# A change to a kernel

A Trainium2 kernel in Tile. Each change is traced through the code before it is run; then its result is given, and at the end why.

## The inputs

From the reference program:

~~~python
D_MODEL = 1024
BATCH = 1
SEQ = 256
DEPTH = 1
PLE_DIM = 256
HEAD_DIM = 64
D_MIX = D_MODEL
SB_HEADS = D_MIX // 2 // HEAD_DIM
RET_HEADS = D_MIX // 2 // HEAD_DIM
SB_WIDTH = SB_HEADS * HEAD_DIM
RET_WIDTH = RET_HEADS * HEAD_DIM
D_IN = 3 * SB_WIDTH + 4 * RET_WIDTH
Q_BLOCK = 128
RET_CHUNK = 128
ROPE_BASE = 10000.0
N_EXPERTS = 32
TOP_K = 4
D_EXPERT = D_MODEL
SWIGLU_LIMIT = 7.0
SWIGLU_ALPHA = 1.702
MOE_BLOCK = 128
EPS = 1e-6
DEPTH_2 = 2
CHUNK = 64
N_MIXERS = 2
N_LAYERS_A = (DEPTH_2 + 1) // 2
N_LAYERS_B = DEPTH_2 // 2
SGU_BLOCK = 128
SGU_WIDTH = 2 * D_MODEL
SGU_GROUPS = 16
SGU_GROUP_DIM = SGU_WIDTH // SGU_GROUPS
RWKV_HEAD_DIM = 64
RWKV_HEADS = D_MODEL // RWKV_HEAD_DIM
DECAY_LORA = 64
AAA_LORA = 64
MV_LORA = 32
GATE_LORA = 128
FFN_HIDDEN = 4 * D_MODEL
RMS_EPS = 1e-6
LN_EPS = 1e-5
GN_EPS = 64e-5
_drawn_inputs = setup_inputs
def setup_inputs(seed=0):
    out = dict(first_inputs(seed))
    for name, value in second_inputs(seed + 1).items():
        if name != "x":
            out[name + "_2"] = value
    return out
def setup_inputs(seed=0):
    import zlib
    import numpy as np
    out = dict(_drawn_inputs(seed))
    spreads = {}
    factors = {'sb_q_gain': 3.634,
     'sb_k_gain': 2.885,
     'b_up_gate': 5.627,
     'b_down': 6.476,
     'g_ple_norm': 8.0,
     'sgu_b_in_2': 6.988,
     'sgu_ln_g_2': 5.258,
     'sgu_ln_b_2': 8.0,
     'rwkv_w_lora_a_2': 8.0,
     'rwkv_w_lora_b_2': 8.0,
     'rwkv_a0_2': 7.311,
     'rwkv_k_k_2': 29.043,
     'rwkv_k_a_2': 5.419,
     'rwkv_ln_g_2': 6.317,
     'rwkv_ln_b_2': 28.106}
    for name, (base, spread) in spreads.items():
        noise = np.random.default_rng([zlib.crc32(name.encode()), seed]).standard_normal(out[name].shape)
        drawn = base * np.exp(spread * noise) if base else spread * noise
        out[name] = __import__('jax').numpy.asarray(drawn.astype(out[name].dtype))
    for name, factor in factors.items():
        out[name] = (out[name] * factor).astype(out[name].dtype)
    return out
~~~

## The kernel

This version passes the check below. Parts that the changes do not touch are left out, as marked.

~~~python
from contextlib import ExitStack
from itertools import chain
import numpy as np
import concourse.bass as bass
import concourse.tile as tile
from concourse import mybir
F32 = mybir.dt.float32
F32R = mybir.dt.float32r
BF16 = mybir.dt.bfloat16
I32 = mybir.dt.int32
U32 = mybir.dt.uint32
AF = mybir.ActivationFunctionType
ALU = mybir.AluOpType
AX = mybir.AxisListType
S = 256
D = 1024
KD = D // 128
NT = S // 128
EXP = 32
# ... lines 20 to 55 left out
def const_tables():
# ... lines 57 to 63 left out
    e = {
        "lt": lt,
        "sel": p[:, None] % 32 == np.arange(EXP)[None, :],
# ... lines 67 to 93 left out
    out, at = {}, 0
# ... lines 95 to 105 left out
class Net:
    def __init__(self, tc, ctx, a):
        self.tc, self.nc, self.ctx, self.a = tc, tc.nc, ctx, a
        self.const = ctx.enter_context(tc.tile_pool(name="const", bufs=1))
        self.wp = ctx.enter_context(tc.tile_pool(name="wp", bufs=RING))
        self.res = ctx.enter_context(tc.tile_pool(name="res", bufs=1))
        self.small = ctx.enter_context(tc.tile_pool(name="small", bufs=2))
        self.ps = ctx.enter_context(tc.tile_pool(name="ps", bufs=1, space=bass.MemoryType.PSUM))
        self.queue, self.live, self.slots, self.rooms = [], [], [], [[self.wp, RING, RING]]
        self.gp, self.grans, self.half, self.got, self.ahead = None, [], 0, [], None
    def stream(self, pieces):
        self.queue += pieces
        self.pump()
    def pump(self):
        while self.queue:
            if self.queue[0][0] == "end":
                self.live.append((*self.queue.pop(0), None))
                continue
            room = next((r for r in self.rooms if r[1]), None)
# ... lines 125 to 128 left out
            if kind == "slot":
                self.slots.append(t)
# ... lines 131 to 133 left out
            self.live.append((kind, v, room))
# ... lines 135 to 137 left out
    def extend(self, pool, n):
        self.rooms.append([pool, n, n])
# ... lines 140 to 142 left out
    def get(self):
        _, v, room = self.live.pop(0)
        self.got.append(room)
# ... lines 146 to 157 left out
    def split(self, src, pool, tag, bufs, engine=None):
# ... lines 159 to 170 left out
    def fill_one(self, engine=None):
# ... lines 172 to 177 left out
        self.grans.append(self.split(v, self.gp, "g", LOOK + 1, engine))
# ... lines 179 to 188 left out
    def granules(self, ctx, side="right"):
        if self.gp:
            return
        self.gp = ctx.enter_context(self.tc.tile_pool(name="gran", bufs=1, side=side))
# ... lines 193 to 196 left out
        ctx.callback(end)
    def mm3(self, out, stat, mov, first, last):
        mm = self.nc.tensor.matmul
        mm(out, stat[0], mov[0], start=first, stop=False)
        mm(out, stat[0], mov[1], start=False, stop=False)
        mm(out, stat[1], mov[0], start=False, stop=last)
    def bank(self, tag, bufs, shape=(128, 512)):
# ... lines 204 to 227 left out
        at, width = offsets([(name, v.shape[1]) for name, v in const_tables()[n].items()])
# ... lines 229 to 251 left out
        rs = self.small.tile([128, NT], F32, tag="rs", name="rs")
# ... lines 253 to 320 left out
    def chunk_T(self, x, after={}):
# ... lines 322 to 331 left out
    def chunk_W(self, x, finish, after={}):
# ... lines 333 to 346 left out
    def splitter(self, src, pool, bufs=3):
        return lambda k: self.split(src[:, k], pool, "xs", bufs)
# ... lines 349 to 359 left out
    def mixers(self, x, xs, room):
        with ExitStack() as ctx, ExitStack() as early:
            self.granules(ctx, "left")
            mr = ctx.enter_context(self.tc.tile_pool(name="mxr", bufs=1))
            mp = early.enter_context(self.tc.tile_pool(name="mx", bufs=1, side="right"))
            def done():
                early.close()
                self.extend(room.enter_context(self.tc.tile_pool(name="more", bufs=1, side="right")), MORE)
            self._mixers(x, xs, mp, mr, done)
    def rope_tables(self, mp):
        nc = self.nc
        pos_i = mp.tile([128, NT], I32, name="pos_i")
# ... lines 372 to 374 left out
        pos = mp.tile([128, NT], F32, name="pos")
        nc.vector.tensor_copy(pos, pos_i)
        tmp = mp.tile([128, 2, 2, NT, 32], F32, name="ang", tag="kT")
# ... lines 378 to 394 left out
        sc = mp.tile([128, 2, NT, 32], F32, name="sc")
        nc.scalar.activation(out=sc, in_=ang, func=AF.Sin)
        rope = {}
        for nm, gname in (("rq", "rq_gain"), ("rk", "rk_gain")):
            tab = mp.tile([128, 2, NT, 64], F32, name="rope" + nm)
# ... lines 400 to 408 left out
    def _mixers(self, x, xs, mp, mr, done):
# ... lines 410 to 413 left out
        z = mp.tile([128, H, 384], F32, name="z", tag="z")
        sp = mp.tile([128, H, 384], F32, name="sp", tag="sp")
        self.load_tables(1, mp)
        qT = xs.rearrange("p t (a s) -> p (t a) s", s=S).rearrange("p (m h) s -> p m h s", h=2)
        nc.gpsimd.memset(qT, 0.0)
        sbq = mp.tile([128, 1], F32, name="sbq")
# ... lines 420 to 437 left out
        def heads(nm):
            pp = psum[nm]
            raw = mp.tile([128, NT, H, HD], F32, name="raw", tag="raw", bufs=3)
            ss = self.small.tile([128, NT * H], F32, tag="ssh", name="ssh")
            for t in range(NT):
                sq = mp.tile([128, H, HD], F32, name="sq", tag="sq", bufs=3)
# ... lines 444 to 454 left out
            if nm[0] == "r":
                rot = mp.tile([128, NT, H, HD], F32, name="rot", tag="raw", bufs=3)
                tab = [rope[nm][:, i].unsqueeze(2).to_broadcast([128, NT, H, HD]) for i in range(2)]
                for t in range(NT):
                    tmp = mp.tile([128, H, HD], F32, name="tmp", tag="sq", bufs=3)
# ... lines 460 to 469 left out
        def heads_T(nm):
            raw = raws[nm]
            out = T[nm] = qT if nm[1] == "q" else mp.tile([128, 4, S], F32, name="kT", tag="kT")
# ... lines 473 to 486 left out
        def values(nm):
            v = V[nm] = mp.tile([128, NT, 576], F32, name=nm)
# ... lines 489 to 596 left out
        rope.update(self.rope_tables(mp))
        self.together((4, chunk("ak")), (4, heads("aq")))
        self.together((4, chunk("rq")), (6, chain(heads_T("aq"), heads("ak"))))
        self.together((4, chunk("rk")), (12, chain(heads_T("ak"), sb_scores())), (5, heads("rq")))
# ... lines 601 to 603 left out
        rsb = self.spread(rs_x, mp)
        self.together((2, values("rv")))
        self.together((4, gate(rsb)), (8, chain(sb_weights(0), sb_weights(4))))
        nc.scalar.activation(out=rgT, in_=rgT, func=AF.Silu)
        yb = mr.tile([128, NT, H, HD], F32, name="yb")
        scs = mp.tile([128, H, 384], F32, name="scs", tag="sp")
# ... lines 610 to 612 left out
        self.together((4, chain(ret_values(0), ret_values(1))))
        self.together((4, chain(sb_values(0), sb_values(2))), (6, chain(normed(0), normed(1))))
# ... lines 615 to 621 left out
        def finish(t, c, p):
# ... lines 623 to 625 left out
            nc.gpsimd.tensor_copy(xs[:, t, c * 512 : (c + 1) * 512], o)
        self.proj_T(get, KD, finish, then=lambda: self.turn_ahead(x))
    def route(self, x, mp, tp_):
# ... lines 629 to 638 left out
        rs = mp.tile([128, NT], F32, name="mrs")
        nc.vector.tensor_copy(rs, self.factors())
        lg = tp_.tile([128, NT, EXP], F32, name="lg")
        gates = mp.tile([128, NT, EXP], F32, name="gates")
        mask = tp_.tile([128, NT, EXP], F32, name="mask")
        mask16 = tp_.tile([128, NT, EXP], BF16, name="mask16")
        rank = mp.tile([128, NT, EXP], F32, name="rank")
# ... lines 646 to 679 left out
        yield rank, gates, rs
# ... lines 681 to 685 left out
        for t in range(NT):
            nc.vector.tensor_scalar(top[:, t, 0:4], top[:, t, 0:4], sums[:, t : t + 1], None, op0=ALU.mult)
            nc.vector.tensor_tensor(hot[:, t], hot[:, t], top[:, t, 0:4].unsqueeze(2).to_broadcast([128, 4, EXP]), op=ALU.mult)
            nc.vector.tensor_reduce(out=gates[:, t], in_=hot[:, t].rearrange("p j e -> p e j"), axis=AX.X, op=ALU.add)
        most = mp.tile([1, 1], F32, name="most")
        self.most = mp.tile([1, 1], I32, name="most_i")
        nc.vector.tensor_reduce(out=most, in_=p[0:1, 128 : 128 + EXP], axis=AX.X, op=ALU.max)
        nc.vector.tensor_copy(self.most, most)
        yield
    def down_biases(self, x, gates, pool):
        nc = self.nc
        gT = pool.tile([EXP, S], F32, name="gT")
        p = self.tp()
        for t in range(NT):
            nc.tensor.transpose(p[:EXP, t * 128 : (t + 1) * 128], gates[:, t], self.tab("ident"))
        nc.vector.tensor_copy(gT, p[:EXP, :S])
        yield
        for t in range(NT):
            for c in range(2):
                p = self.ms()
                nc.tensor.matmul(p, gT[:, t * 128 : (t + 1) * 128], self.bd[:, c * 512 : (c + 1) * 512], start=True, stop=True)
                o = x[:, t, c * 512 : (c + 1) * 512]
                nc.vector.tensor_tensor(o, o, p, op=ALU.add)
            yield
    def moe_consts(self, res):
        nc, a = self.nc, self.a
        self.load_tables(4, res)
        self.wr = res.tile([128, KD + 3, EXP], F32, name="wr")
        nc.gpsimd.memset(self.wr[:, KD:], 0.0)
        nc.gpsimd.dma_start(out=self.wr[:, :KD], in_=a["w_router"][0].rearrange("(k p) e -> p k e", p=128))
        self.lt16 = res.tile([128, 128], BF16, name="lt16")
        nc.gpsimd.tensor_copy(self.lt16, self.tab("lt"))
        self.ones16 = res.tile([128, 128], BF16, name="ones16")
        nc.gpsimd.memset(self.ones16, 1.0)
        self.sel16 = res.tile([96, EXP], BF16, name="sel16")
        nc.gpsimd.tensor_copy(self.sel16, self.tab("sel")[:96])
    def expert_biases(self, pool):
        nc, a = self.nc, self.a
        self.bu = pool.tile([EXP, 2 * D], F32, name="bu_f")
        nc.gpsimd.dma_start(out=self.bu, in_=a["b_up_gate"][0])
        self.bd = pool.tile([EXP, D], F32, name="bd")
        nc.gpsimd.dma_start(out=self.bd, in_=a["b_down"][0])
    def up_biases(self, pool, tmp):
        nc = self.nc
        self.bu16 = pool.tile([96, 2 * D], BF16, name="bu16")
        h = tmp.tile([EXP, 2 * D], BF16, name="bu_h")
        for j in range(3):
            nc.vector.tensor_copy(h, self.bu)
            nc.vector.tensor_copy(self.bu16[j * 32 : (j + 1) * 32], h)
            if j < 2:
                nc.vector.tensor_tensor(self.bu, self.bu, h, op=ALU.subtract)
    def onehot(self, slots, rs, engine=None):
        o = self.ma.tile([128, NT, 2, CAP], F32, name="oh", tag="oh")
        for i, (rank, e) in enumerate(slots):
            for t in range(NT):
                (engine or self.nc.gpsimd).tensor_scalar(
                    o[:, t, i], self.tab("iota"), rank[:, t, e : e + 1], rs[:, t : t + 1], op0=ALU.is_equal, op1=ALU.mult
                )
        return o.rearrange("p t i s -> p t (i s)")
    def gated_onehot(self, slots, gates, engine=None):
        g = self.ma.tile([128, NT, 2, CAP], F32, name="go", tag="go")
        for i, (rank, e) in enumerate(slots):
            for t in range(NT):
                (engine or self.nc.gpsimd).tensor_scalar(
                    g[:, t, i], self.tab("iota"), rank[:, t, e : e + 1], gates[:, t, e : e + 1], op0=ALU.is_equal, op1=ALU.mult
                )
        return g.rearrange("p t i s -> p t (i s)")
    def gather(self, o, xs, xeT):
        nc = self.nc
        for c in range(2):
            p = self.tp()
            for j in range(4):
                f0 = (4 * c + j) * 128
                for t in range(NT):
                    nc.tensor.matmul(p[:, j * 128 : (j + 1) * 128], xs[:, t, f0 : f0 + 128], o[:, t], start=t == 0, stop=t == NT - 1)
            g = self.col("g_ffn")[:, 4 * c : 4 * c + 4].unsqueeze(2).to_broadcast([128, 4, 128])
            nc.vector.tensor_tensor(xeT[:, 4 * c : 4 * c + 4], p.rearrange("p (j s) -> p j s", j=4), g, op=ALU.mult)
            yield
    def gate_T(self, go, goT):
        nc = self.nc
        p = self.tp()
        for t in range(NT):
            nc.tensor.transpose(p[:, t * 128 : (t + 1) * 128], go[:, t], self.tab("ident"))
        nc.scalar.activation(out=goT, in_=p[:, :S], func=AF.Copy)
# ... lines 770 to 776 stand in the diff
        for k in range(KD):
            w = next(pieces)
            for n, p in enumerate(banks):
                for i in range(2):
                    nc.tensor.matmul(
                        p[i * 64 : i * 64 + 64], xeT[:, k, i * CAP : (i + 1) * CAP], w[i][:, 0, n * 512 : (n + 1) * 512],
                        start=k == 0, stop=False,
                    )
            if k < KD - 1:
# ... lines 786 to 791 stand in the diff
                nc.tensor.matmul(
                    p[i * 64 : i * 64 + 64], sel[i].to_broadcast([96, CAP]), self.bu16[:, n * 512 : (n + 1) * 512], start=False, stop=True
                )
        h = self.mp.tile([128, D], F32, name="h", tag="h")
        for c in range(2):
            g = self.mp.tile([128, 512], F32, name="g", tag="g", bufs=2)
            l = self.mp.tile([128, 512], F32, name="l", tag="l", bufs=2)
            o = h[:, c * 512 : (c + 1) * 512]
            nc.vector.tensor_scalar(g, banks[c], 7.0, None, op0=ALU.min)
            nc.scalar.activation(out=o, in_=g, func=AF.Sigmoid, scale=1.702)
            nc.vector.tensor_scalar(l, banks[2 + c], 7.0, -7.0, op0=ALU.min, op1=ALU.max)
            nc.vector.scalar_tensor_tensor(l, l, 1.0, g, op0=ALU.add, op1=ALU.mult)
            nc.vector.tensor_tensor(o, l, o, op=ALU.mult)
        return h
    def down(self, h, pieces):
        nc = self.nc
        hT = self.mp.tile([128, KD, 128], F32, name="hT", tag="hT")
        for c in range(2):
            p = self.tp()
            for j in range(4):
                nc.tensor.transpose(p[:, j * 128 : (j + 1) * 128], h[:, c * 512 + j * 128 :][:, :128], self.tab("ident"))
            nc.vector.tensor_copy(hT[:, 4 * c : 4 * c + 4].rearrange("p j s -> p (j s)"), p)
        banks = [self.acc() for _ in range(2)]
        for k in range(0, KD, 2):
            w = next(pieces)
            for kk in range(2):
                for c, p in enumerate(banks):
                    for i in range(2):
                        nc.tensor.matmul(
                            p[i * 64 : i * 64 + 64], hT[:, k + kk, i * CAP : (i + 1) * CAP], w[i][:, kk, c * 512 : (c + 1) * 512],
                            start=k + kk == 0, stop=k + kk == KD - 1,
                        )
        next(pieces)
        y = self.mp.tile([128, D], F32, name="y", tag="y")
        for c, p in enumerate(banks):
            nc.scalar.activation(out=y[:, c * 512 : (c + 1) * 512], in_=p, func=AF.Copy)
        return y
    def combine(self, x, y, goT):
        nc = self.nc
        for c in range(2):
            for t in range(NT):
                p = self.ms()
                nc.tensor.matmul(p, goT[:, t * 128 : (t + 1) * 128], y[:, c * 512 : (c + 1) * 512], start=True, stop=True)
                o = x[:, t, c * 512 : (c + 1) * 512]
                nc.vector.tensor_tensor(o, o, p, op=ALU.add)
                yield
    def moe(self, x, xs, room, opened, aside={}):
        nc, tc, a = self.nc, self.tc, self.a
        with ExitStack() as ctx:
            self.extend(room.enter_context(tc.tile_pool(name="rest", bufs=1, side="right")), REST)
            m1 = ctx.enter_context(tc.tile_pool(name="moe1", bufs=1))
            self.ma = ctx.enter_context(tc.tile_pool(name="moea", bufs=1))
            pair = lambda e: [(rank, e), (rank, e + 1)]
            with tc.tile_pool(name="moe0", bufs=1) as m0:
                steps = self.route(x, m1, m0)
                rank, gates, rs = next(steps)
                xeT, goT = self.slot_tiles()
# ... lines 849 to 868 stand in the diff
                        between.append(steps)
                else:
                    for _ in more:
                        pass
                    self.overflow(x, xs, rank, gates, rs)
                    (xeT, goT), steps = prepared(e)
                    for _ in steps:
# ... lines 876 to 882 stand in the diff
                    self.withdraw()
                if e == 10:
                    room.close()
                    opened()
                if e in aside:
                    aside[e]()
            for _ in range(3):
                next(more)
            self.turn_ahead(x)
            next(more)
            self.fill()
    def pair_pieces(self):
        for n in range(12):
            yield self.get(), self.get()
            self.free()
            self.free()
            if n in (7, 11):
                yield None
    def overflow(self, x, xs, rank, gates, rs):
        nc, tc, a = self.nc, self.tc, self.a
        most = nc.values_load(self.most, min_val=0, max_val=S)
        with tc.If(most > CAP):
            with tc.tile_pool(name="ovf", bufs=1) as op, tc.For_i(0, EXP, 1) as e:
                re = op.tile([128, NT, 1], F32, name="re")
                ge = op.tile([128, NT, 1], F32, name="ge")
                se = op.tile([96, 1], BF16, name="se")
                nc.gpsimd.dma_start(out=re, in_=rank[:, :, bass.ds(e, 1)], allow_slow_non_contiguous=True)
                nc.gpsimd.dma_start(out=ge, in_=gates[:, :, bass.ds(e, 1)], allow_slow_non_contiguous=True)
                nc.gpsimd.dma_start(out=se, in_=self.sel16[:, bass.ds(e, 1)], allow_slow_non_contiguous=True)
                def pieces():
                    for n in range(12):
                        w = op.tile([128, PIECE], F32, tag="ow", name="ow")
                        src, nk = (a["w_up_gate"], 1) if n < 8 else (a["w_down"], 2)
                        r0 = n % 8 * nk * 128
                        w = w.rearrange("p (k n) -> p k n", k=nk)
                        nc.gpsimd.dma_start(
                            out=w, in_=src[0][bass.ds(e, 1), r0 : r0 + nk * 128].rearrange("a (k p) n -> p (a k) n", p=128)
                        )
                        yield w, w
                        if n in (7, 11):
                            yield None
                for base in range(CAP, S, 2 * CAP):
                    ps = pieces()
                    slots = []
                    for b in (base, base + CAP):
                        r = op.tile([128, NT, 1], F32, name="rb", tag="rb", bufs=2)
                        nc.gpsimd.tensor_scalar(r, re, -float(b), None, op0=ALU.add)
                        slots.append((r, 0))
                    xeT, goT = self.slot_tiles()
                    for _ in chain(self.gather(self.onehot(slots, rs), xs, xeT), self.gate_T(self.gated_onehot(slots, ge), goT)):
                        pass
                    for _ in self.combine(x, self.down(self.up([se, se], xeT, ps), ps), goT):
                        pass
    def ple_ahead(self, pool):
        nc, tc, a = self.nc, self.tc, self.a
        self.pe = pool.tile([128, NT, D], F32, name="pe")
        with tc.tile_pool(name="plea", bufs=1) as pp:
            p = pp.tile([128, NT, 256], F32, name="p")
            nc.gpsimd.dma_start(out=p, in_=a["p"][0, 0].rearrange("(t p) d -> p t d", p=128))
            pt = self.tp()
            for k in range(2):
                for t in range(NT):
                    nc.tensor.transpose(pt[:, (k * NT + t) * 128 :][:, :128], p[:, t, k * 128 : (k + 1) * 128], self.tab("ident"))
            pT = pp.tile([128, 2, S], F32, name="pT")
            nc.vector.tensor_copy(pT.rearrange("p k s -> p (k s)"), pt)
            w = self.get()
            for t in range(NT):
                for c in range(2):
                    b = self.ms()
                    for k in range(2):
                        nc.tensor.matmul(
                            b, pT[:, k, t * 128 : (t + 1) * 128], w[:, k, c * 512 : (c + 1) * 512], start=k == 0, stop=k == 1
                        )
                    nc.vector.tensor_copy(self.pe[:, t, c * 512 : (c + 1) * 512], b)
            self.free()
    def ple(self, x):
        nc, tc, a = self.nc, self.tc, self.a
        with ExitStack() as ctx:
            pp = ctx.enter_context(tc.tile_pool(name="ple", bufs=1))
            self.granules(ctx)
            xT, late = self.to_T3(x, self.col("g_ple"), pp)
            self.fill()
            gate = pp.tile([128, NT, D], F32, name="gate")
            rs, done = None, []
            def finish(t, c, b):
                cs = slice(c * 512, (c + 1) * 512)
                o = gate[:, t, cs]
                nc.scalar.activation(out=o, in_=b, func=AF.Sigmoid, scale=rs[:, t : t + 1])
                nc.vector.tensor_tensor(o, o, self.pe[:, t, cs], op=ALU.mult)
                nc.vector.tensor_tensor(x[:, t, cs], x[:, t, cs], o, op=ALU.add)
                done.append((t, c))
                if len(done) > 1:
                    self.square(x, *done[-2])
            def get(k):
                nonlocal rs
                if k == 1:
                    late()
                if k == 2:
                    self.load_sqrt()
                    self.squares(x)
                    rs = self.factors()
                    self.ssq = self.small.tile([128, NT, 2], F32, tag="ssq", name="ssq")
                return [v[:, k] for v in xT]
            self.proj_T(get, KD, finish)
            self.turn_ahead(x)
            self.square(x, *done[-1])
    def ffn(self, x, gain, then=None):
        nc, tc = self.nc, self.tc
        with ExitStack() as ctx:
            fp = ctx.enter_context(tc.tile_pool(name="ffn", bufs=1))
            self.granules(ctx)
            xT, late = self.to_T3(x, gain, fp)
            self.fill()
            rs = self.factors()
            rs2 = fp.tile([128, NT], F32, name="rs2")
            nc.vector.tensor_tensor(rs2, rs, rs, op=ALU.mult)
            h = fp.tile([128, 32, S], F32, name="h1")
            for n in range(8):
                def finish(m, p):
                    r = fp.tile([128, S], F32, tag="relu", name="relu", bufs=3)
                    nc.scalar.activation(out=r, in_=p, func=AF.Relu)
                    nc.vector.tensor_tensor(h[:, 4 * n + m], r, r, op=ALU.mult)
                self.chunk_W(xT, finish, {} if n else {0: late})
            self.proj_T(self.splitter(h, fp), 32, self.add_to(x, rs2), then=then)
    def sgu_consts(self, res):
        nc, tc, a = self.nc, self.tc, self.a
        self.wsT = res.tile([128, 16, 128], F32, name="wsT")
        self.se = res.tile([128, 16, 128], F32, name="sgu_e")
        with tc.tile_pool(name="sguw", bufs=1) as sp:
            ws = sp.tile([128, 16, 128], F32, name="ws")
            nc.gpsimd.dma_start(out=ws, in_=a["sgu_w_s_2"][0].rearrange("g i j -> i g j"))
            nc.vector.memset(ws[0:64, :, 64:128], 0.0)
            nc.gpsimd.dma_start(out=self.se, in_=a["sgu_b_s_2"][0:1].partition_broadcast(128).rearrange("p a g i -> p (a g) i"))
            for g in range(0, 16, 4):
                p = self.tp()
                for j in range(4):
                    nc.tensor.transpose(p[:, j * 128 : (j + 1) * 128], ws[:, g + j], self.tab("ident"))
                nc.vector.tensor_copy(self.wsT[:, g : g + 4].rearrange("p g i -> p (g i)"), p)
            for g in range(0, 16, 4):
                p = self.ms()
                nc.tensor.matmul(p, self.tab("ones"), self.wsT[:, g : g + 4].rearrange("p g i -> p (g i)"), start=True, stop=True)
                for j in range(4):
                    nc.vector.scalar_tensor_tensor(
                        self.se[:, g + j], p[:, j * 128 : (j + 1) * 128], self.col("sgu_b")[:, g + j : g + j + 1], self.se[:, g + j],
                        op0=ALU.mult, op1=ALU.add,
                    )
    def sgu_bias(self, tile):
        self.vb = tile.rearrange("p t d -> p (t d)").rearrange("p (c n) -> p c n", n=512)
        self.nc.gpsimd.dma_start(
            out=self.vb.rearrange("p c n -> p (c n)"),
            in_=self.a["sgu_b_in_2"][:, 2048:].partition_broadcast(128).rearrange("p a n -> p (a n)"),
        )
    def sgu(self, x):
        nc, tc, a = self.nc, self.tc, self.a
        with ExitStack() as ctx:
            sp = ctx.enter_context(tc.tile_pool(name="sgu", bufs=1))
            self.granules(ctx)
            xT, late = self.to_T3(x, self.col("nmix")[:, 0:8], sp)
            self.fill()
            rs = self.factors()
            u = sp.tile([128, 16, S], F32, name="u")
# ... lines 1044 to 1050 stand in the diff
                    nc.vector.scalar_tensor_tensor(o, p, rs[:, t : t + 1], self.vb[:, c], op0=ALU.mult, op1=ALU.add)
                    nc.scalar.activation(out=o, in_=o, func=AF.Gelu)
                    nc.vector.bn_stats(out=st[:, t, c], in_=o)
            mv = sp.tile([128, NT, 2], F32, name="mv")
            rv = sp.tile([128, NT], F32, name="rv")
            for t in range(NT):
                nc.vector.bn_aggr(out=mv[:, t], in_=st[:, t])
            self.rstd(rv, mv[:, :, 1], 1, 1e-5)
            for t in range(NT):
                for c in range(4):
                    o = v[:, t, c * 512 : (c + 1) * 512]
                    nc.gpsimd.tensor_scalar(o, o, mv[:, t, 0:1], rv[:, t : t + 1], op0=ALU.subtract, op1=ALU.mult)
            for n in range(4):
                def finish(m, p):
                    m += 4 * n
                    z = sp.tile([128, S], F32, tag="gate", name="gate", bufs=3)
                    nc.vector.tensor_tensor(z, p, rsb, op=ALU.mult)
                    nc.scalar.activation(out=u[:, m], in_=z, func=AF.Gelu, bias=self.col("sgu_bu")[:, m : m + 1])
                self.chunk_W(xT, finish)
            def gated(g):
                p = self.ms() if g % 2 else self.tp()
                for t in range(NT):
                    nc.tensor.matmul(p[:, t * 128 : (t + 1) * 128], v[:, t, g * 128 : (g + 1) * 128], self.wsT[:, g], start=True, stop=True)
                s = sp.tile([128, NT, 128], F32, tag="gate", name="gate", bufs=3)
                nc.vector.scalar_tensor_tensor(
                    s, p[:, :S].rearrange("p (t i) -> p t i", t=NT), self.col("sgu_g")[:, g : g + 1],
                    self.se[:, g].unsqueeze(1).to_broadcast([128, NT, 128]), op0=ALU.mult, op1=ALU.add,
                )
                nc.vector.tensor_tensor(u[:, g], u[:, g], s.rearrange("p t i -> p (t i)"), op=ALU.mult)
                return self.split(u[:, g], sp, "xs", 3)
            ahead = [gated(0), gated(1)]
            def get(k):
                if k + 2 < 16:
                    ahead.append(gated(k + 2))
                return ahead.pop(0)
            self.proj_T(get, 16, self.add_to(x), then=lambda: self.turn_ahead(x))
    def rwkv(self, x, gc):
        with ExitStack() as ctx:
            rp = ctx.enter_context(self.tc.tile_pool(name="rk", bufs=1))
            self._rwkv(x, rp, gc, ctx)
        self.give(7)
    def _rwkv(self, x, rp, gc, ctx):
        nc, tc, a = self.nc, self.tc, self.a
        NCH, C, HP = 4, 64, 8
        ident = self.tab("ident")
        small, col = self.small, self.col
        mm = nc.tensor.matmul
        left, right, late = ExitStack(), ExitStack(), ExitStack()
        self.granules(gc)
        self.load_tables(2, rp)
        sel = self.tab("sel64")
        ar = rp.tile([128, 2, HP, S], F32, name="ar")
        kz = rp.tile([128, 34, C], F32, name="kz")
        sg = rp.tile([128, S], F32, name="sg")
        pc = rp.tile([128, HP, NCH], F32, name="pc")
        bon = rp.tile([128, NCH, 8], F32, name="bon")
        bonus = rp.tile([128, HP, 2], F32, name="bonus")
        ka1 = rp.tile([128, HP], F32, name="ka1")
        kk, r = ar[:, 0], ar[:, 1]
        k2 = kz[:, 1:33].rearrange("p (m c) t -> p m (c t)", m=HP)
        tiles = [self.scratch() for _ in range(7)]
        view = lambda t: t.rearrange("p (m s) -> p m s", m=HP)
        kka, pinv, cum = (view(t) for t in tiles[:3])
        xA, xB = ([view(t).bitcast(F32R) for t in tiles[i : i + 2]] for i in (3, 5))
        for b in (0, 33):
            nc.gpsimd.tensor_copy(kz[:, b], sel)
        rm2 = right.enter_context(tc.tile_pool(name="rm2", bufs=1, side="right"))
        rm = left.enter_context(tc.tile_pool(name="rm", bufs=1))
        self.load_tables(3, rm)
        la = rm.tile([128, KD, 128], F32, name="la")
        lam = rm.tile([128, KD, 128], F32, name="lam")
        lb = rm.tile([128, D], F32, name="lb")
        gla = rm.tile([128, KD, 128], F32, name="gla")
        lo = rm.tile([128, 2 * S], F32, name="lo")
        hT = rm.tile([128, KD, S + 1], F32, name="rhT")
        xx = rm.tile([128, KD, S], F32, name="xx")
        xg = rm.tile([128, KD, S], F32, name="xg")
        xm = rm.tile([128, KD, S], F32, name="xm")
        for o, wa, wb in ((0, "rwkv_w_lora_a_2", "rwkv_w_lora_b_2"), (64, "rwkv_a_lora_a_2", "rwkv_a_lora_b_2")):
            nc.sync.dma_start(out=la[:, :, o : o + 64], in_=a[wa][0].rearrange("(k p) n -> p k n", p=128))
# ... lines 1131 to 1134 left out
        rs = self.factors()
        diag = []
        for t in range(NT):
            diag.append(small.tile([128, 128], F32, tag="diag", name="diag"))
# ... lines 1139 to 1246 left out
        right.close()
# ... lines 1248 to 1251 left out
        left.close()
        rb = left.enter_context(tc.tile_pool(name="rb", bufs=1))
# ... lines 1254 to 1330 left out
        rb2 = left.enter_context(tc.tile_pool(name="rb2", bufs=1))
# ... lines 1332 to 1378 left out
        for c in range(NCH):
# ... lines 1380 to 1383 left out
            next(work)
# ... lines 1385 to 1410 left out
        gc.close()
# ... lines 1412 to 1419 left out
        rc = left.enter_context(tc.tile_pool(name="rc", bufs=1))
# ... lines 1421 to 1442 left out
        def maps(c):
# ... lines 1444 to 1460 left out
            def total(g, j0):
# ... lines 1462 to 1464 left out
                for j in range(2):
                    m = 4 * g + j0 + j
                    kt = kz[:, 1 + m * NCH + c]
                    lo, hi = (kt, sel) if g == 0 else (sel, kt)
                    for half in range(1 if last else 2):
                        o = q[:, j * 256 + half * 128 :][:, :128]
                        m1, m2 = (dpc[:, m], bB[:, c, m]) if half else (heads(br, m), heads(be, m))
                        mm(o[0:64], lo, m1, start=True, stop=False)
                        mm(o[64:128], hi, m1, start=True, stop=False)
# ... lines 1474 to 1537 left out
        first, out = maps(0), values_out()
        for _ in range(2):
            next(first)
        for _ in range(4):
            next(first)
            next(out)
        nc.gpsimd.memset(vx[0][64:128, 0], 0.0)
        nc.gpsimd.memset(vx[1][0:64, 0], 0.0)
        self.together((4, first), (2, gated(0)))
# ... lines 1547 to 1553 left out
        before = normed(c - 1)
        self.together((2, before))
        left.close()
        self.granules(gc)
        xp = ctx.enter_context(tc.tile_pool(name="ro", bufs=1))
        xs = [[xp.tile([128, S], F32R, name=f"xs{k}{i}") for i in range(2)] for k in range(KD)]
        def operand(k, t, engine=None):
            ts = slice(t * 128, t * 128 + 128)
            return self.split_to(yT[:, k, ts], *[v[:, ts] for v in xs[k]], engine)
# ... lines 1563 to 1572 left out
        w.append(self.grans.pop(0))
        self.together((4, last[1]))
        def begun(product):
            for t in range(NT):
# ... lines 1577 to 1580 left out
                for k in range(ahead):
                    for n in range(2):
                        product(t, n, k, w[k], xs[k])
        def get(k):
            for t in range(NT):
                operand(k, t)
            return xs[k]
        self.proj_T(get, KD, self.add_to(x), (ahead, begun), lambda: self.turn_ahead(x))
    def together(self, *streams):
        steps = []
        for j, (n, _, *first) in enumerate(streams):
            first = first[0] if first else 0
            steps += [(first + (1 - first) * i / n, j) for i in range(n)]
        for _, j in sorted(steps):
            next(streams[j][1])
# ... lines 1596 to 1600 left out
        rs = self.factors()
# ... lines 1602 to 1620 left out
def raw(pieces):
    return [("raw", ap) for _, ap in pieces]
# ... lines 1623 to 1648 left out
def network(tc, a, out):
    with ExitStack() as ctx, tc.manual_schedule():
        net = Net(tc, ctx, a)
# ... lines 1652 to 1656 left out
        with ExitStack() as gc:
            with ExitStack() as c:
                mx = c.enter_context(tc.tile_pool(name="moex", bufs=1))
                xs = mx.tile([128, NT, D], F32, name="xs")
                net.moe_consts(mx)
                room = ExitStack()
                net.mixers(x, xs, room)
                def opened():
                    net.granules(gc)
                    net.sc = c.enter_context(tc.tile_pool(name="sguc", bufs=1, side="right"))
                net.moe(x, xs, room, opened, {12: lambda: net.ple_ahead(net.sc), 16: lambda: net.sgu_consts(net.sc)})
                net.sgu_bias(xs)
# ... lines 1669 to 1672 left out
            with tc.tile_pool(name="fin", bufs=1) as fp:
# ... lines 1674 to 1676 left out
def kernel(**inputs):
    import concourse.bacc as bacc
    from concourse.bass_utils import run_bass_kernel_spmd
# ... lines 1680 to 1691 left out
~~~

## The check

Each version is built for the chip and then run in the instruction-level simulator with its race detector on. The run must end, and the outputs must be finite and agree with the reference within bounds. A version can fail by a data race, a semaphore race, a deadlock, NaN or inf, wrong values, a read of memory that it has not written, or a refusal by the build. The simulator fills memory that was never written with NaN and refuses most reads of bytes that still belong to an earlier tile. Tile gives a tile its slot at its first write; tiles of one tag take their slots in the order in which the code first writes them, while other ready work may be reordered; a deadlock over slots is found when the kernel is built. The race detector takes semaphore waits and drains, with what follows from them, as order. Queue order serves between TensorE's matmuls and transposes, except in the row-tile case below; on another engine it does not order a compute instruction's write after an earlier compute instruction's read, whatever the distance. It also counts as data races, when nothing orders them, two engines on one PSUM bank and 32-partition quadrant, reads included; two matmuls from different row tiles of one tiling mode into one bank and quadrant; and two Pool instructions in which different Q7 cores both read or both write the same 16 partitions, the cores being counted from each operand's start partition. A wait on an engine's compute instruction covers its earlier compute instructions. Most reads of SBUF or PSUM bytes last written under another tensor's name are refused, padding included.

## Change 1, to the kernel above

~~~diff
--- before.py
+++ after.py
@@ -770,7 +770,7 @@
         yield
     def slot_tiles(self):
         return self.ma.tile([128, KD, 128], F32, name="xeT", tag="xeT", bufs=2), self.ma.tile([128, S], F32, name="goT", tag="goT", bufs=2)
-    def up(self, sel, xeT, pieces, between=()):
+    def up(self, sel, xeT, pieces, between=(), behind=None):
         nc = self.nc
         between = iter(between)
         banks = [self.acc() for _ in range(4)]
@@ -786,6 +786,8 @@
                 next(between, None)
         for _ in between:
             pass
+        if behind:
+            behind()
         next(pieces)
         for n, p in enumerate(banks):
             for i in range(2):
@@ -849,20 +851,24 @@
                 gather = self.gather(self.onehot(pair(0), rs, nc.vector), xs, xeT)
                 next(gather)
                 next(steps)
-            with tc.tile_pool(name="moeb", bufs=1) as mb:
-                self.expert_biases(mb)
-                go = self.gated_onehot(pair(0), gates)
-                self.up_biases(m1, mb)
-                first = self.down_biases(x, gates, mb)
-                next(first)
-            self.mp = ctx.enter_context(tc.tile_pool(name="moe", bufs=1))
+            biases = ExitStack()
+            mb = biases.enter_context(tc.tile_pool(name="moeb", bufs=1))
+            self.expert_biases(mb)
+            go = self.gated_onehot(pair(0), gates, nc.vector)
+            self.up_biases(m1, mb)
+            def behind():
+                biases.close()
+                self.mp = ctx.enter_context(tc.tile_pool(name="moe", bufs=1))
             more = ()
             def prepared(e):
                 xeT, goT = self.slot_tiles()
-                oh, go = self.onehot(pair(e), rs), self.gated_onehot(pair(e), gates)
-                return (xeT, goT), chain(self.gather(oh, xs, xeT), self.gate_T(go, goT))
+                def steps():
+                    oh, go = self.onehot(pair(e), rs), self.gated_onehot(pair(e), gates)
+                    yield from self.gather(oh, xs, xeT)
+                    yield from self.gate_T(go, goT)
+                return (xeT, goT), steps()
             for e in range(0, EXP, 2):
-                between = [more] if e else [gather, self.gate_T(go, goT), first]
+                between = [more] if e else [gather, self.down_biases(x, gates, mb), self.gate_T(go, goT)]
                 if e + 2 < EXP:
                     if e + 4 < EXP:
                         nxt, steps = prepared(e + 2)
@@ -876,7 +882,7 @@
                         pass
                 pieces = self.pair_pieces()
                 sel = [self.sel16[:, e + i : e + i + 1] for i in range(2)]
-                h = self.up(sel, xeT, pieces, chain(*between))
+                h = self.up(sel, xeT, pieces, chain(*between), None if e else behind)
                 more = self.combine(x, self.down(h, pieces), goT)
                 xeT, goT = nxt
                 if e == 8:
@@ -1044,7 +1050,7 @@
             v = sp.tile([128, NT, 2048], F32, name="v")
             st = sp.tile([128, NT, 4, 6], F32, name="st")
             for c in range(4):
-                if c == 1:
+                if c == 2:
                     rsb = self.spread(rs, sp)
                 for t, p in enumerate(self.chunk_T(xT, {} if c else {1: late})):
                     o = v[:, t, c * 512 : (c + 1) * 512]
~~~

### Trace

1. The hunks, in order.
- Hunk 1: `up` gains the argument `behind=None`.
- Hunk 2: `behind()` runs after the drain of `between` and before `next(pieces)` and the bias matmuls.
- Hunk 3: the pool `moeb` (`bu`, `bd`, `bu_h`, `gT`) is held in an ExitStack and closed in `behind`, which then opens `self.mp` ("moe"). The first `gated_onehot` moves to `nc.vector`. `down_biases` moves whole into `between`, ahead of `gate_T`. `prepared` builds `oh` and `go` lazily inside a generator.
- Hunk 4: `behind` is passed to `up` for e = 0 only.
- Hunk 5: in `sgu`, `rsb = self.spread(rs, sp)` moves from c == 1 to c == 2.

2. Is `self.mp` set before its first use? In `up` the first use is `h = self.mp.tile([128, D], F32, name="h", tag="h")`, after the bias matmuls. `behind()` stands above them. `down` runs after `up`. `overflow` runs at e = 30, where `up` gets no `behind` and `self.mp` has existed since e = 0. The steps in `between` at e = 0 draw from `self.ma` (`oh`, `go`, `xeT`, `goT`), from `mb` (`gT`) and from PSUM. None of them touches `self.mp`.

3. Does any step use `mb` after it closes? `pool.tile([EXP, S], F32, name="gT")` now runs at the first `next` of `down_biases`. The generator is fully drained by `for _ in between: pass`, which precedes `behind()`. So `gT`, and the four matmuls that read `gT` and `self.bd`, are traced before `biases.close()`. The bias matmuls after `behind` read `self.bu16`, which `up_biases(m1, mb)` takes from `m1`, and `sel16`, which lives in `moex`. Both pools stay open. The "moe" tiles that reuse the `moeb` bytes are first written after the release of `bd` and `gT`, and that release depends on all their readers.

4. Is the pool nesting intact? Left side before the change: `moe1`, `moea`, `moe0` (closed), `moeb` (closed), `moe`. After the change the sequence is the same, with the close of `moeb` and the open of `moe` falling inside `up` at e = 0. Between the open and the close of `moeb` the printed lines open no pool: `room.close()` and `opened()` come at e == 10. `moeb` and `moe` are still never open together. `xeT` and `goT` come from `moea`, below both, so the peak space is unchanged.

5. The order of steps at e = 0, by hand. `up` calls `next(between, None)` after k = 0..6, seven times. The line `between.append(steps)` adds the steps for pair 2.
- next 1: `gather` c = 1 writes `xeT[:, 4:8]`, needed from k = 4.
- next 2: four... the transposes of `gates[:, t]` (NT = 2, so two) and the copy to `gT`.
- next 3 and 4: `down_biases` t = 0 and t = 1.
- next 5: `gate_T(go, goT)` for pair 0.
- next 6: `onehot(pair(2))`, `gated_onehot(pair(2))` and `gather` c = 0.
- next 7: `gather` c = 1; the drain runs `gate_T` for pair 2.
`xeT[:, 4:8]` is written after k = 0, three trips before its first reader.

6. The tags `oh` and `go` carry no `bufs` and sit in `moea`, which has `bufs=1`. Can the second tile wait on a slot whose reader is queued behind it? The first `oh` is last read at next 1. The first `go` is last read by the transposes at next 5. The second pair is written at next 6, after both. With `gated_onehot` on VectorE for pair 0, its four `tensor_scalar` writes precede `up_biases`, and the slot is free since it is the first tile of the tag. For e = 14, `between` is `more` (four `combine` steps) followed by the steps of pair 16. The `oh` and `go` of pair 14 were read entirely during e = 12. Every write thus follows in program order the last read of the slot's earlier tile, and no cycle forms.

7. The tags `xeT` and `goT`, `bufs=2`. `slot_tiles()` is still called eagerly, but a slot is taken at the first write. At e = 14 the `combine` of pair 12 reads its `goT` in steps 1 to 4. `gate_T` for pair 16 writes afterwards, while pair 14 holds the other slot. At e = 0, `goT` of pair 0 is written at next 5 and that of pair 2 in the drain, two tiles in two slots.

8. The last trips. At e = 28, `e + 4 < EXP` fails, so `prepared` is not called. At e = 30 the branch drains `more`, runs `overflow`, calls `prepared(e)` and drains `steps` at once, so laziness alters nothing there. The closure takes `e`, `xeT` and `goT` from the scope of `prepared`, not the loop, so late binding cannot shift the pair. `rank`, `rs` and `gates` are never rebound.

9. Values. `gates` is written after `yield rank, gates, rs`, by the `next(steps)` inside `moe0`, before `gated_onehot` and `down_biases` read it. `down_biases` adds into `x`, while `gather` reads the copy `xs`, so the later add leaves the expert input alone. All four adds land at nexts 3 and 4, before the first `combine` at e = 2. The Trainium skill page "DVE: scalar operands, raw-bit mode, write accounting and state across instructions" requires two pointer scalars of one instruction to share a dtype. `rank[:, t, e : e + 1]` and `gates[:, t, e : e + 1]` are both F32, in SBUF, starting at partition 0 as `iota` does.

10. PSUM. The `self.tp()` of `down_biases` is now taken while four `acc` banks hold open groups. The Trainium skill page "PSUM — Partial Sum Buffer" says a first matmul clears the written bits of its own bank only, and `p` is a separate tile from `banks`. It is written by two transposes and read by `tensor_copy(gT, p[:EXP, :S])` in the same step, so its slot is released before the `tp()` of `gate_T` writes at next 5. The `bufs` of `tp`, `ms` and `acc` are in the lines left out.

11. Hunk 5. `rsb` is first read in `finish` under `for n in range(4)`, after the whole `c` loop, and c == 2 is reached. `rs` is read by the `scalar_tensor_tensor` of every c through 3, so it is live at c == 2. The body of `spread` is left out; any PSUM tile it takes falls between two `chunk_T` calls, whose banks are drained by the reads of trip c = 1.

12. No step reached a fault. The riskiest new action is the close of `moeb` and the open of `moe` in the middle of `up`, with `gT` and `bd` read just before. The line `for _ in between: pass` ahead of `if behind:` closes it. The remaining exposure is in the unseen PSUM ring sizes. The version should pass.

Verdict before the run: it passes the check (chance of passing: 90 in 100).

### Result

The version passed the check.

## Why change 1 passed

A near version deadlocked:

~~~text
DeadlockException: Deadlock detected!
Tile go_1511 (needed by I-1512, InstTensorScalarPtr from kernel.py::749) is waiting for a slot of tag 'go' (without tag= or offset=, a tile's tag is its name) of pool 'moea' (bufs=1); all of that tag's slots are held by go_1489.
Tile w_1671 (needed by I-1672, InstDMACopy from kernel.py::133) is waiting for a slot of tag 'w' (without tag= or offset=, a tile's tag is its name) of pool 'wp' (bufs=9); all of that tag's slots are held by w_1232, w_1288, w_1538, w_1540, w_1555, w_1557, w_1573, w_1575, w_1653.
If the tiles on a line above must be live at the same time, raise bufs= for their tag or give some of them another tag.
[cut]
~~~

From that version to this one:

~~~diff
--- before.py
+++ after.py
@@ -863,14 +863,15 @@
             def prepared(e):
                 xeT, goT = self.slot_tiles()
-                oh, go = self.onehot(pair(e), rs), self.gated_onehot(pair(e), gates)
-                return (xeT, goT), chain(self.gather(oh, xs, xeT), self.gate_T(go, goT))
+                def steps():
+                    oh, go = self.onehot(pair(e), rs), self.gated_onehot(pair(e), gates)
+                    yield from self.gather(oh, xs, xeT)
+                    yield from self.gate_T(go, goT)
+                return (xeT, goT), steps()
             for e in range(0, EXP, 2):
-                between = [more] if e else [gather, self.down_biases(x, gates, mb)]
+                between = [more] if e else [gather, self.down_biases(x, gates, mb), self.gate_T(go, goT)]
                 if e + 2 < EXP:
                     if e + 4 < EXP:
                         nxt, steps = prepared(e + 2)
                         between.append(steps)
-                    if not e:
-                        between.append(self.gate_T(go, goT))
                 else:
                     for _ in more:
~~~

The tightest place is the tag `go` in `moea`, which the message prints as `bufs=1`. At e = 0 two tiles want that one slot: the `go` of pair 0, written before the loop, and the `go` of pair 2. The rule comes from the message and from how Tile allocates: a tile takes its slot at its first write and waits until the holder's last reader has run.

In the near version `prepared(2)` wrote the second `go` at once, in the `tensor_scalar` of `gated_onehot`, and `self.gate_T(go, goT)` for pair 0 was appended after `steps`. Pair 2's transposes of `go` thus stood on TensorE ahead of pair 0's, the only reads that free the slot. The message shows `go_1511` waiting on `go_1489`, which are pairs 2 and 0: the 21 numbers between them match what the code traces there, four writes of `go`, two tiles and eight instructions of `up_biases`, two tiles of `slot_tiles`, and `oh` with its four writes. The waiting `w_1671` is likely a consequence of the stalled TensorE. The build gave no program.

The line that keeps this version right is `[gather, self.down_biases(x, gates, mb), self.gate_T(go, goT)]`, followed by `between.append(steps)`. Pair 0's read comes at the fifth step, and `steps()` delays pair 2's write to the sixth. The original kernel also wrote `go` eagerly, but listed pair 0's `gate_T` before `steps`, and it passed. No run of eager writes with this version's order is shown.

On a chip. No chip run of this version is shown, and a pass in the simulator leaves that open.

The trace in hindsight. Steps 5 and 6 decided it: the first `go` is last read at next 5 and the second is written at next 6, the order that the near version reversed. The counts of step 5 recount correctly: seven calls, and eight steps with one left to the drain.

Step 10 rested on the left-out `bufs` of `tp`, `ms` and `acc`, and step 11 on the left-out body of `spread`; the pass settles both for the check. Step 12 named the closing of `moeb` as the riskiest action, while the near run points to the `go` slot of step 6.

To carry over. When a change under `tc.manual_schedule()` reorders interleaved generator steps that share a `bufs=1` tag, list for each tile its first write and last read, and check that the earlier tile's last reader is issued before the later tile's first write and before any reader of the later tile where they are on the same engine, and that it needs nothing queued behind that write or those readers on another engine.
